# A change to a kernel

A Trainium2 kernel in Tile. Each change is traced through the code before it is run; then its result is given, and at the end why.

## The inputs

From the reference program:

~~~python
D_MODEL = 1024
BATCH = 1
SEQ = 256
DEPTH = 1
CONV_W = D_MODEL
CONV_K = 3
M_HEADS = 8
M_V = D_MODEL
M_DV = M_V // M_HEADS
M_DK = M_DV // 2
M_QK = M_HEADS * M_DK
QK_CONV_K = 4
CHUNK = 64
P_HEADS = 8
N_KEYS = 128
N_EXPERTS = N_KEYS * N_KEYS
P_TOPK = 16
P_DQ = 256
P_DKH = P_DQ // 2
P_BLOCK = 128
EPS = 1e-6
_IN_SIZES = (CONV_W, CONV_W, CONV_W, M_QK, M_QK, M_V, M_V, M_HEADS, M_HEADS, D_MODEL, D_MODEL)
IN_WIDTH = sum(_IN_SIZES)
SPLIT_IDX = tuple(int(s) for s in np.cumsum(_IN_SIZES)[:-1])
HEAD_DIM = 64
N_ATTN_HEADS = 8
ATTN_WIDTH = N_ATTN_HEADS * HEAD_DIM
LRU_WIDTH = D_MODEL - ATTN_WIDTH
N_LRU_BLOCKS = 8
LRU_BLOCK = LRU_WIDTH // N_LRU_BLOCKS
MIX_WIDTH = ATTN_WIDTH + LRU_WIDTH
IN_WIDTH_2 = 3 * ATTN_WIDTH + 2 * LRU_WIDTH
CONV_WIDTH = 4
LRU_C = 8.0
D_FF = 4 * D_MODEL
BLOCK_Q = 128
_drawn_inputs = setup_inputs
def setup_inputs(seed=0):
    out = dict(first_inputs(seed))
    for name, value in second_inputs(seed + 1).items():
        if name != "x":
            out[name + "_2"] = value
    return out
def setup_inputs(seed=0):
    import zlib
    import numpy as np
    out = dict(_drawn_inputs(seed))
    spreads = {}
    factors = {'norm1_pre': 2.814,
     'norm1_post': 3.609,
     'b_igate': 64.0,
     'mh_norm_w': 6.229,
     'norm2_post': 8.0,
     'norm1_g_2': 4.39,
     'conv_b_2': 6.39,
     'b_rg_2': 37.788,
     'b_ig_2': 31.492,
     'q_norm_g_2': 8.0,
     'k_norm_g_2': 8.0,
     'norm2_g_2': 9.342}
    for name, (base, spread) in spreads.items():
        noise = np.random.default_rng([zlib.crc32(name.encode()), seed]).standard_normal(out[name].shape)
        drawn = base * np.exp(spread * noise) if base else spread * noise
        out[name] = __import__('jax').numpy.asarray(drawn.astype(out[name].dtype))
    for name, factor in factors.items():
        out[name] = (out[name] * factor).astype(out[name].dtype)
    return out
~~~

## The kernel

This version passes the check below. Parts that the changes do not touch are left out, as marked.

~~~python
from contextlib import ExitStack
import numpy as np
import concourse.bass as bass
import concourse.tile as tile
from concourse import mybir
from concourse._compat import with_exitstack
F32 = mybir.dt.float32
F32R = mybir.dt.float32r
F16 = mybir.dt.float16
I32 = mybir.dt.int32
U32 = mybir.dt.uint32
AF = mybir.ActivationFunctionType
ALU = mybir.AluOpType
AX = mybir.AxisListType
PSUM = bass.MemoryType.PSUM
D, S, H, NE, TK = 1024, 256, 8, 128, 16
EPS = 1e-6
# ... lines 18 to 26 stand in the diff
F1 = 10
F3 = 2
LB = ('', ())
KO = 3
F2 = 10
KA = 0
KB = 2
NZ, NR, NW, ZR, NX, NY = (7, 1.7, 1.5, 50, 1.05, 1.05)
GROUPS = [(0, 1), (1, 2), (2, 4), (4, 8)]
RUNS = [(a, 16 // (lo + 1)) for lo, hi in GROUPS for a in range(lo, hi)]
NC50 = sum(n for _, n in RUNS) + 8
COLS = {}
_at = 0
for _n, _w in [("n1pre", 8), ("n1post", 8), ("n2pre", 8), ("n2post", 8), ("bada", 48), ("wca", 24), ("wcqk", 32),
               ("mhw", 8), ("n12", 8), ("n22", 8), ("wc2", 16), ("bc2", 4), ("brg", 4), ("big", 4), ("lam", 4),
               ("qg", 1), ("kg", 1), ("bif", 1), ("c", 8)]:
    COLS[_n] = (_at, _w)
    _at += _w
NCOL = _at
CST = {}
NCST = {}
for _t, _l in {"a": [("ident", 128), ("e2", 142), ("sel2", 16)], "b": [("mneg", 128), ("eh", 47), ("dup", 40), ("sel", 8)],
               "c": [("mneg2", 128), ("tri", 128)]}.items():
    _at = 0
    for _n, _w in _l:
        CST[_n] = (_t, _at, _w)
        _at += _w
    NCST[_t] = _at
def constants():
# ... lines 56 to 60 left out
    at("ident")[:] = np.eye(128)
# ... lines 62 to 73 left out
    i16 = np.repeat(np.arange(128), TB)[None, :].repeat(128, 0).astype(np.float16)
    start, size = np.zeros(16), np.zeros(16)
    start[1:8] = np.cumsum([n for _, n in RUNS])[:7]
    start[8:] = sum(n for _, n in RUNS) + np.arange(8)
    size[1:] = np.diff(start)
    pick = np.stack([start, size, np.arange(16)]).repeat(4, 1)[None].repeat(128, 0).astype(np.float16)
    return c, np.ascontiguousarray(i16), pick.reshape(128, 3 * 64)
class Banks:
# ... lines 82 to 84 left out
    def __getitem__(self, at):
        _, j, s = at
        return self.t[j // 2][:, j % 2, s]
@with_exitstack
def body(ctx: ExitStack, tc: tile.TileContext, a: dict):
    nc = tc.nc
    V, A, G, T, SY = nc.vector, nc.scalar, nc.gpsimd, nc.tensor, nc.sync
# ... lines 92 to 103 left out
    col = cp.tile([128, NCOL], F32, name="col")
    epsc = cp.tile([128, 1], F32, name="epsc")
    ones = cp.tile([128, 128], F32, name="ones")
    def C(n, i=None, w=128):
        t, o, ww = CST[n]
        return cst[t][:, o:o + ww] if i is None else cst[t][:, o + i * w:o + i * w + w]
    def K(n, j=0):
        o, _ = COLS[n]
        return col[:, o + j:o + j + 1]
    def KS(n):
        o, w = COLS[n]
        return col[:, o:o + w]
    def load(src):
        raw = sp.tile([128, 2048], F32, tag="raw", name="raw", bufs=3)
        d = SY.dma_start(out=raw, in_=src)
        if len(first) < 3:
            first.append(tc.keep_in_program_order(d))
        return raw
    first = []
    sps = [sp] * 3
    def split(raw, on=V, by=A):
        sps.append(sps.pop(0))
        n = sps.count(sps[0])
        wh = sps[0].tile([128, 1024], F32R, tag="wh", name="wh", bufs=n)
        wl = sps[0].tile([128, 1024], F32R, tag="wl", name="wl", bufs=n)
        by.copy(wh, raw) if by is A else by.tensor_copy(wh, raw)
        last = on.tensor_sub(wl, raw, wh)
        if on is V:
            low_part[:] = [last]
        return wh, wl
    low_part = []
    def chunks(src, blocks, ready=(), late={}, pool_=()):
        at = 0
        for b in blocks:
            raw = ready[b] if b < len(ready) else load(src[b])
            for i in range(2):
                half_ = raw[:, i * 1024:(i + 1) * 1024]
                by, ins = late.get(at, (A, None))
                with tc.issue_after(ins.ins) if ins else ExitStack():
                    made = split(half_, G if at in pool_ else V, by)
                at += 1
                yield made
    def mm3(ps, w, x, start=False, stop=False, skip=False):
        (wh, wl), (xh, xl) = w, x
        n = xl.shape[-1]
        T.matmul(ps, lhsT=wh, rhs=xh, start=start, stop=False, skip_group_check=skip)
        T.matmul(ps[:, :n], lhsT=wh, rhs=xl, start=False, stop=False, skip_group_check=skip)
        return T.matmul(ps, lhsT=wl, rhs=xh, start=False, stop=stop, skip_group_check=skip)
# ... lines 152 to 156 left out
    def wide(ws, out, ps_tile, xh, xl, scale=None):
        ps = [ps_tile() for _ in range(2)]
        for i in range(2):
            wh, wl = next(ws)
# ... lines 161 to 167 left out
        for t in range(2):
            if scale is None:
                o = out(t)
                A.copy(o, ps[t].rearrange("p (a n) -> p a n", n=o.shape[-1]))
            else:
                A.activation(out(t), ps[t], AF.Copy, scale=scale[:, t:t + 1])
    def gemms(pss, ws, xh, xl, n=256, at={}, outer=0):
        for k in range(8):
            for ps, (wh, wl) in zip(pss, ws):
# ... lines 177 to 180 left out
        def low(ps, wl, k):
            return T.matmul(ps, lhsT=wl[:, k * 128:(k + 1) * 128], rhs=xh[:, k, :n], start=False, stop=k == 7)
        for k in range(outer):
# ... lines 184 to 186 left out
            with tc.issue_after(last.ins) if k in at else ExitStack():
                for ps, (_, wl) in zip(pss, ws):
                    last = low(ps, wl, k)
        with tc.issue_after(last.ins):
            for ps, (_, wl) in zip(pss, ws):
                for k in range(outer, 8):
                    last = low(ps, wl, k)
# ... lines 194 to 200 left out
    def acc_tok(acc, *steps, first=False, last=False, then=lambda t, c: None):
        for t in range(2):
            ts_ = slice(t * 128, (t + 1) * 128)
            for c in range(2):
                cs = slice(c * 512, (c + 1) * 512)
                for n, ((wh, wl), (xh, xl)) in enumerate(steps):
                    T.matmul(acc[t][c], lhsT=xh[:, ts_], rhs=wh[:, cs], start=first and n == 0, stop=False)
                    T.matmul(acc[t][c], lhsT=xl[:, ts_], rhs=wh[:, cs], start=False, stop=False)
                    T.matmul(acc[t][c], lhsT=xh[:, ts_], rhs=wl[:, cs], start=False, stop=last and n == len(steps) - 1)
                then(t, c)
    def split_act(hi, lo, src, scale=None):
        if scale is None:
            A.copy(hi, src)
            V.tensor_sub(lo, src, hi)
        else:
            A.activation(hi, src, AF.Copy, scale=scale)
            V.scalar_tensor_tensor(out=lo, in0=src, scalar=scale, in1=hi.bitcast(F32), op0=ALU.mult, op1=ALU.subtract)
    def rsqrt(pool_, ss, scale, eps, n=128):
        s = sp.tile([128, 256], F32, tag="rs", name="rs", bufs=1)
        r = pool_.tile([128, 256], F32, tag="rr", name="rr", bufs=1)
        A.activation(s[:n], ss, AF.Sqrt, bias=eps, scale=scale)
        V.reciprocal(r[:n], s[:n])
        return r
    def table(name):
        tc.keep_in_program_order(A.preload_act_table_set(name))
    def presum(pool_, src, n=8, on=V):
        total = sp.tile([128, 256], F32, tag="rs", name="total", bufs=1)
        A.activation(total, src[:, 0, :], AF.Square)
        for j in range(1, n):
            sq = pool_.tile([128, 256], F32, tag="sq", name="sq", bufs=4)
            A.activation(sq, src[:, j, :], AF.Square)
# ... lines 232 to 234 left out
    def squares(pool_, ps, src, total, n=8):
        T.matmul(ps, lhsT=ones, rhs=total, start=True, stop=n == 8)
        for j in range(n, 8):
            sq = pool_.tile([128, 256], F32, tag="sq", name="sq", bufs=4)
            last = A.activation(sq, src[:, j, :], AF.Square)
            T.matmul(ps, lhsT=ones, rhs=sq, start=False, stop=j == 7)
        return last if n < 8 else None
    def sums(pool_, ps, src, total, n=8):
        last = None
        for j in range(n - 1 if n else 0, 8):
            sq = total
            if j >= n:
                sq = pool_.tile([128, 256], F32, tag="sq", name="sq", bufs=4)
                last = A.activation(sq, src[:, j, :], AF.Square)
            for t in range(2):
                mm = T.matmul(ps[:, 256 + t:257 + t], lhsT=sq[:, t * 128:(t + 1) * 128], rhs=ones[:, 0:1],
                              start=j == max(n - 1, 0) and t == 0, stop=j == 7, skip_group_check=True)
        return last, mm
    def fill(ps, n, after=None):
        with tc.issue_after(after.ins) if after else ExitStack():
            for _ in range(n):
                T.matmul(ps[:, :128], lhsT=ones, rhs=ones, start=True, stop=True)
    def norm(pool_, ps, spare=None, after=None, n=(0, 0)):
        c = pool_.tile([128, 4], F32, tag="rc", name="rc", bufs=1)
        root = A.activation(c[:, 0:2], ps[:, 256:258], AF.Sqrt, bias=epsc, scale=1.0 / D)
# ... lines 260 to 262 left out
        for t in range(2):
            mm = T.matmul(ps[:, t * 128:(t + 1) * 128], lhsT=c[:, 2 + t:3 + t].to_broadcast([128, 128]), rhs=C("ident"),
                          start=t == 0, stop=t == 1, skip_group_check=True)
# ... lines 266 to 268 left out
        return r, mm, root, inv, A.copy(r, ps[:, :256])
    def scaled(src, gain, hh, hl, j):
        A.activation(hh[:, j, :256], src[:, j, :], AF.Copy, scale=gain[:, j:j + 1])
        V.scalar_tensor_tensor(out=hl[:, j, :256], in0=src[:, j, :], scalar=gain[:, j:j + 1],
                               in1=hh[:, j, :256].bitcast(F32), op0=ALU.mult, op1=ALU.subtract)
    def biased(u, bias, hh, hl, j):
        A.activation(hh[:, j, :256], u, AF.Identity, bias=bias[:, j:j + 1])
        return V.scalar_tensor_tensor(out=hl[:, j, :256], in0=u, scalar=bias[:, j:j + 1], in1=hh[:, j, :256].bitcast(F32),
                               op0=ALU.add, op1=ALU.subtract)
    def modulated(pool_, src, r, gain, bias, hh, hl):
        for j in range(8):
            u = pool_.tile([128, 256], F32, tag="u", name="u", bufs=2)
            V.scalar_tensor_tensor(out=u, in0=src[:, j, :], scalar=gain[:, j:j + 1], in1=r, op0=ALU.mult, op1=ALU.mult)
            last = biased(u, bias, hh, hl, j)
        return last
    def norm_tokens(acc, yt, rt):
        def ended(t, c):
# ... lines 286 to 289 left out
            A.activation(rt[:, t, 3:4], rt[:, t, 2:3], AF.Sqrt, bias=epsc, scale=1.0 / D)
            V.reciprocal(rt[:, t, 4:5], rt[:, t, 3:4])
            A.activation(yt[:, t, 0:512], acc[t][0], AF.Copy, scale=rt[:, t, 4:5])
            V.tensor_scalar(out=yt[:, t, 512:1024], in0=acc[t][1], scalar1=rt[:, t, 4:5], scalar2=None, op0=ALU.mult)
        return ended
    def turn_and_add(yt, turned, gain, then, n):
        for t in range(2):
            ts_ = slice(t * 128, (t + 1) * 128)
            for j in range(8):
                T.transpose(turned[t][j // 4][:, j % 4 * 128:j % 4 * 128 + 128], yt[:, t, j * 128:(j + 1) * 128],
                            C("ident"))
            if t == 0:
                fill(mmt(), n)
            for j in range(8):
                V.scalar_tensor_tensor(out=x[:, j, ts_], in0=turned[t][j // 4][:, j % 4 * 128:j % 4 * 128 + 128],
                                       scalar=gain[:, j:j + 1], in1=x[:, j, ts_], op0=ALU.mult, op1=ALU.add)
# ... lines 306 to 308 left out
    def advance(gens, n=1):
        due[0] += n
        for _ in range(int(due[0])):
# ... lines 312 to 336 left out
    ada = cp.tile([128, 48], F32, name="ada")
    prm = cp.tile([128, 32], F32, name="prm")
    lru = cp.tile([128, 17], F32, name="lru")
    def lru_constants(pool_):
        lam = KS("lam")
        sv = pool_.tile([128, 8, 4], F32, name="sv")
        V.scalar_tensor_tensor(out=sv[:, 0, :], in0=lam, scalar=-1.0, in1=lam, op0=ALU.mult, op1=ALU.min)
# ... lines 344 to 355 left out
        V.tensor_scalar(out=sv[:, 7, :], in0=lam, scalar1=-1.0, scalar2=0.0, op0=ALU.mult, op1=ALU.max)
        V.scalar_tensor_tensor(out=sv[:, 7, :], in0=sv[:, 6, :], scalar=2.0, in1=sv[:, 7, :], op0=ALU.mult, op1=ALU.add)
        V.tensor_scalar_mul(lru[:, 0:4], sv[:, 7, :], 2.0)
        V.tensor_scalar_mul(lru[:, 13:17], sv[:, 7, :], -4.0)
        V.tensor_scalar_mul(lru[:, 4:8], KS("brg"), 0.5)
        V.tensor_scalar_mul(lru[:, 8:12], KS("big"), 0.5)
        V.tensor_mul(lru[:, 12:13], K("qg"), K("kg"))
        V.tensor_scalar_mul(lru[:, 12:13], lru[:, 12:13], 0.125)
    with ExitStack() as p1:
        f8 = pool("f8", stack=p1)
        m1 = pool("m1", stack=p1)
        sps.append(pool("sp1", stack=p1))
        crow = m1.tile([128, 1024], F32, name="crow")
        cc = m1.tile([128, 8], F32, name="ccol")
        tc.keep_in_program_order(SY.dma_start(out=cc, in_=a["c"]))
        A.dma_start(out=col, in_=a["cols"])
        A.dma_start(out=cst["a"], in_=a["ca"])
        def slot_of(name, slot, dt=F32):
            return f8.tile([128, 2080], dt, tag=f"s{slot}", name=name)
        def big(name, slot, dt=F32):
            return slot_of(name, slot, dt)[:, :2048].rearrange("p (j n) -> p j n", j=8)
        def product(raw, j):
            scr = m1.tile([128, 1024], F32, tag="adas", name="scr", bufs=1)
            return V.scalar_tensor_tensor(out=scr, in0=raw, scalar=0.5, in1=crow, op0=ALU.mult, op1=ALU.mult,
                                          accum_out=ada[:, j:j + 1])
        def adapt():
            for b in range(16):
                raw = m1.tile([128, 2048], F32, tag="araw", name="araw", bufs=2)
                SY.dma_start(out=raw, in_=a["wada"][8 + b])
                for i in range(2):
                    tc.keep_in_program_order(product(raw[:, i * 1024:(i + 1) * 1024], 16 + 2 * b + i))
                    yield
        bo, _ = COLS["bada"]
        def gains(at, w, out, one):
            V.tensor_add(out, ada[:, at:at + 8], col[:, bo + at:bo + at + 8])
            return V.scalar_tensor_tensor(out=out, in0=out, scalar=one, in1=w, op0=ALU.add, op1=ALU.mult)
        hh, hl = halves()
        pm = ExitStack()
        psl = pool("psl", PSUM, pm)
        def bank(tag, n=512):
            return psl.tile([128, 512], F32, tag=tag, name=tag, bufs=1)[:, :n]
# ... lines 397 to 405 stand in the diff
        A1, B1, one, half, cs, ct = (m1.tile([128, 8], F32, name=n) for n in ("A1", "B1", "one", "half", "cs", "ct"))
        rc = m1.tile([128, 4], F32, tag="rc", name="rc", bufs=1)
# ... lines 408 to 426 stand in the diff
        def load_c(e, _):
            A.activation(ct, cc, AF.Tanh, scale=0.5)
            V.scalar_tensor_tensor(out=cs, in0=ct, scalar=1.0, in1=cc, op0=ALU.add, op1=ALU.mult)
            V.tensor_scalar_add(one, col[:, bo + 8:bo + 16], 1.0)
            V.tensor_mul(one, one, KS("n1pre"))
# ... lines 432 to 451 stand in the diff
                A.activation(sq, x[:, j, :], AF.Square)
                plan(e + 1, sums_of, sq, j)
        def sums_of(sq, j):
            for t in range(2):
                T.matmul(aux[:, 256 + t:257 + t], lhsT=sq[:, t * 128:(t + 1) * 128], rhs=ones[:, 0:1],
                         start=j == 0 and t == 0, stop=j == 7, skip_group_check=True)
        def norm_of():
            A.activation(rc[:, 0:2], aux[:, 256:258], AF.Sqrt, bias=epsc, scale=1.0 / D)
            V.reciprocal(rc[:, 2:4], rc[:, 0:2])
            for t in range(2):
                T.matmul(aux[:, t * 128:(t + 1) * 128], lhsT=rc[:, 2 + t:3 + t].to_broadcast([128, 128]), rhs=C("ident"),
                         start=False, stop=t == 1, skip_group_check=True)
            A.copy(r1, aux[:, :256])
        def load_w(e, n):
            if n == 6:
                raws[3] = sp.tile([128, 2048], F32, tag="raw", name="raw", bufs=3)
            p = halfload(raws[n // 2], a["wqk"][n // 2], n % 2)
            if n < 4:
                sps.append(sps.pop(0))
                nb = sps.count(sps[0])
                wh, wl = (sps[0].tile([128, 1024], F32R, tag=t, name=t, bufs=nb) for t in ("wh", "wl"))
            else:
                t = f8.tile([128, 2080], F32R, tag=f"s{n - 2 if n < 7 else 9}", name="w4")
                wh, wl = t[:, :1024], t[:, 1024:2048]
            A.copy(wh, p)
            ws.append((wh, wl))
            plan(e + 1, lambda: V.tensor_sub(wl, p, wh.bitcast(F32)))
            if n < 7:
# ... lines 480 to 501 stand in the diff
        def normed_of(k):
# ... lines 503 to 518 stand in the diff
        ready_w, ready_s, ready_b = [], [], []
        def first_products(n, k):
            if n is None:
                ready_s.append(k)
                pairs = [(i, k) for i in ready_w]
            else:
                ready_w.append(n)
                pairs = [(n, i) for i in ready_s]
            for n, k in pairs:
                T.matmul(pss[n][:, :256], lhsT=ws[n][0][:, k * 128:(k + 1) * 128], rhs=xh[:, k, :256], start=k == 0,
                         stop=False, skip_group_check=True)
        def last_products(n, k):
            if n is None:
                ready_b.append(k)
                pairs = [(i, k) for i in low]
            else:
                low.append(n)
                pairs = [(n, i) for i in ready_b]
            for n, k in pairs:
                for w_, x_ in ((0, xl), (1, xh)):
# ... lines 539 to 545 stand in the diff
            for f, args in agenda[e]:
                f(*args)
        qz = big("qz", 2)
        G.memset(qz, 0.0)
        bg = []
        bg_ada = [adapt()]
        def later_gains():
            gains(16, KS("n1post"), prm[:, 0:8], 0.0)
            gains(32, KS("n2pre"), prm[:, 8:16], 1.0)
            V.tensor_add(prm[:, 16:24], ada[:, 24:32], col[:, bo + 24:bo + 32])
            return gains(40, KS("n2post"), prm[:, 24:32], 0.0)
        kk = big("kk", 3)
        def conv(src, taps, w, out, j):
            A.activation(out, src[:, 0:256], AF.Copy, scale=w(0, j))
            for i in range(1, taps):
                V.scalar_tensor_tensor(out=out, in0=src[:, i:i + 256], scalar=w(i, j), in1=out, op0=ALU.mult,
                                       op1=ALU.add)
        def unit_qk(ps, j):
            pad = m1.tile([128, 259], F32, tag="pad", name="pad", bufs=2)
            V.memset(pad[:, 0:3], 0.0)
            if j < 7:
                V.tensor_reduce(out=B1[:, j:j + 1], in_=ps[:, 256:258], axis=AX.X, op=ALU.add)
                V.tensor_mul(pad[:, 3:259], ps[:, :256], r1)
                A.activation(pad[:, 3:259], pad[:, 3:259], AF.Identity, bias=B1[:, j:j + 1])
            else:
                A.copy(pad[:, 3:259], ps)
            y = m1.tile([128, 256], F32, tag="cv", name="cv", bufs=2)
            conv(pad, 4, lambda i, j: K("wcqk", 8 * i + j), y, j)
            t = m1.tile([128, 256], F32, tag="cvt", name="cvt", bufs=2)
            A.activation(t, y, AF.Tanh, scale=0.5)
            if j < 4:
                for i in range(2):
                    s_ = slice(64 * i, 64 * i + 64)
                    V.scalar_tensor_tensor(out=qz[s_, 2 * j + i, :], in0=t[s_], scalar=1.0, in1=y[s_], op0=ALU.add,
                                           op1=ALU.mult)
            else:
                V.scalar_tensor_tensor(out=kk[:, j - 4, :], in0=t, scalar=1.0, in1=y, op0=ALU.add, op1=ALU.mult)
        floor = m1.tile([40, 256], F32, name="floor")
        negm = m1.tile([40, 256], F32R, name="negm")
        selr = m1.tile([40, 8], F32R, name="selr")
        def spread_row(row, h):
            ps = bct()
            T.matmul(ps, lhsT=selr[:, h:h + 1].to_broadcast([40, 128]), rhs=row, start=True, stop=True)
            return ps
        def parts(out, src, at):
            n = out.shape[0]
            A.copy(out, src)
            V.tensor_sub(out[at:], src[at:n], out[at:].bitcast(F32))
        acol = m1.tile([128, 2, 2, 8], F32, name="acol")
        rw = m1.tile([128, 5, 256], F32, name="rw")
        def gates(wif):
            wifh, wifl = (m1.tile([128, 8, 72], F32R, name=n) for n in ("wifh", "wifl"))
            A.copy(selr, C("sel")[:40])
            split_act(wifh, wifl, wif)
            pif = bank("num", 256)
            for k in range(8):
                mm3(pif[:72], (wifh[:, k, :], wifl[:, k, :]), (hh[:, k, :256], hl[:, k, :256]), start=k == 0, stop=k == 7)
            V.tensor_scalar(out=rw[:72, 0, :], in0=pif[:72], scalar1=K("bif")[:72], scalar2=None, op0=ALU.add)
            f = rw[64:72]
            V.scalar_tensor_tensor(out=f[:, 1, :], in0=f[:, 0, :], scalar=-1.0, in1=f[:, 0, :], op0=ALU.mult, op1=ALU.min)
            A.activation(f[:, 2, :], f[:, 1, :], AF.Exp)
            A.activation(f[:, 3, :], f[:, 2, :], AF.Ln, bias=1.0)
# ... lines 608 to 610 left out
            T.matmul(pf[:40], lhsT=C("dup")[64:72], rhs=f[:, 4, :], start=True, stop=True)
            g = rw[:40]
            V.tensor_copy(g[:, 1, :], pf[:40])
            onesr = ones[:40, 0:1].to_broadcast([40, 256])
            V.tensor_tensor_scan(out=g[:, 2, :], data0=onesr, data1=g[:, 1, :], initial=0.0, op0=ALU.mult, op1=ALU.add)
            V.tensor_sub(g[:, 3, :], g[:, 0, :], g[:, 2, :])
            V.tensor_tensor_scan(out=g[:, 4, :], data0=onesr, data1=g[:, 3, :], initial=0.0, op0=ALU.mult, op1=ALU.max)
            V.tensor_add(g[:, 1, :], g[:, 2, :], g[:, 4, :])
            A.activation(floor, g[:, 1, :], AF.Exp, scale=-1.0)
# ... lines 620 to 622 left out
            for t in range(2):
                T.transpose(pt[:, 8 * t:8 * t + 8], g[:8, 3, t * 128:(t + 1) * 128], C("ident")[:8, :8])
                T.transpose(pt[:, 16 + 8 * t:24 + 8 * t], floor[:8, t * 128:(t + 1) * 128], C("ident")[:8, :8])
            V.tensor_copy(acol, pt[:, :32].rearrange("p (i t h) -> p i t h", i=2, t=2))
        v = slot_of("v", 4).rearrange("p (t h n) -> p t h n", t=2, h=8)
        V.memset(v[:, :, :, 128:130], 1.0)
        cv = chunks(a["wv"], range(4), pool_=PV)
        cst["b"] = m1.tile([128, NCST["b"]], F32, name="cb")
        for t in ORD2.split():
            n = int(t[1])
            if t[0] == "l":
                wif = m1.tile([128, 8, 72], F32, name="wif")
                tc.keep_in_program_order(SY.dma_start(out=wif, in_=a["wif"].rearrange("p (k n) -> p k n", k=8)))
                SY.dma_start(out=cst["b"], in_=a["cb"])
            elif t[0] == "q":
                pss.append(mmt())
                gemm(pss[-1], ws[7], hh, hl)
            elif t[0] == "u":
                unit_qk(pss[n], n)
# ... lines 642 to 645 left out
        num_, sto = big("num", 5).rearrange("p (t j) n -> p t (j n)", t=2), big("sto", 9)
        dv = m1.tile([128, 4, 8, 2], F32, name="dv")
        def head(h):
            sc = bank("sc", 384)
            kj = kk[:, h // 2, :]
            T.matmul(sc[:, 0:256], lhsT=kj[:, 0:128], rhs=qz[:, h, :], start=True, stop=True)
            T.matmul(sc[:, 256:384], lhsT=kj[:, 128:256], rhs=qz[:, h, 128:256], start=True, stop=True)
            nb = spread_row(negm, h)
            yield
            w = m1.tile([128, 384], F32, tag="mw", name="mw", bufs=2)
            V.scalar_tensor_tensor(out=w[:, 0:128], in0=nb[:, 0:128], scalar=acol[:, 0, 0, h:h + 1], in1=C("mneg"),
                                   op0=ALU.add, op1=ALU.add)
            V.scalar_tensor_tensor(out=w[:, 256:384], in0=nb[:, 128:256], scalar=acol[:, 0, 1, h:h + 1], in1=C("mneg"),
                                   op0=ALU.add, op1=ALU.add)
            V.tensor_scalar(out=w[:, 128:256], in0=nb[:, 128:256], scalar1=acol[:, 0, 0, h:h + 1], scalar2=None,
                            op0=ALU.add)
            A.activation(w, w, AF.Exp)
            yield
            V.scalar_tensor_tensor(out=w, in0=sc, scalar=0.03125, in1=w, op0=ALU.mult, op1=ALU.mult)
            yield
            num = bank("num").rearrange("p (t n) -> p t n", t=2)
            for t, i in ((0, 0), (1, 0), (1, 1)):
                T.matmul(num[:, t, :130], lhsT=w[:, (t + i) * 128:(t + i + 1) * 128], rhs=v[:, i, h, :],
                         start=t == 0, stop=(t, i) != (1, 0), skip_group_check=True)
            yield
            d = dv[:, :, h, :]
            A.activation(d[:, 0, :], num[:, :, 128], AF.Abs)
            V.tensor_max(d[:, 0, :], d[:, 0, :], acol[:, 1, :, h])
            V.scalar_tensor_tensor(out=d[:, 0, :], in0=d[:, 0, :], scalar=EPS * 128.0, in1=d[:, 0, :], op0=ALU.mult,
                                   op1=ALU.mult)
            sq = m1.tile([128, 256], F32, tag="sq", name="sq", bufs=4)
            for t in range(2):
                A.activation(sq[:, :128], num[:, t, :128], AF.Square, accum_out=d[:, 1, t:t + 1])
            A.copy(num_[:, :, h * 128:(h + 1) * 128], num[:, :, :128])
# ... lines 680 to 686 left out
        for j in range(8):
            pc = mmt()
            gemm(pc, next(cw), hh, hl)
            cc = m1.tile([128, 256], F32, tag="cc", name="cc", bufs=2)
            A.copy(cc, pc)
# ... lines 692 to 694 left out
            pad = m1.tile([128, 259], F32, tag="pad", name="pad", bufs=2)
            V.memset(pad[:, 0:2], 0.0)
            V.tensor_mul(pad[:, 2:258], px, cc)
            y = m1.tile([128, 256], F32, tag="cv", name="cv", bufs=2)
# ... lines 699 to 704 left out
            if j in ORD3:
                unit_qk(pss[ORD3[j]], ORD3[j])
            advance(bg, 2)
            advance(bg_ada, 2)
        for j, w in enumerate(chunks(a["wo"], range(4))):
            ps = mmt()
            gemm(ps, w, hh, hl)
            A.activation(sto[:, j, :], ps, AF.Tanh, scale=0.5)
# ... lines 713 to 717 left out
        A.activation(dv[:, 2], dv[:, 2], AF.Sqrt, scale=4.0 / 128.0)
        V.reciprocal(dv[:, 3], dv[:, 2])
        tga, tgm = big("tga", 2), big("tgm", 3)
        for j, w in enumerate(chunks(a["wga"], range(4))):
            ps = mmt()
            gemm(ps, w, hh, hl)
            A.activation(tga[:, j, :], ps, AF.Tanh, scale=0.5)
            advance(bg_ada)
        ymh, yml = big("ymh", 4, F32R), big("yml", 8, F32R)
        def normed():
            for h in range(8):
                ps = bct()
                for t in range(2):
                    n = num_[:, t, h * 128:(h + 1) * 128]
                    A.activation(n, n, AF.Copy, scale=dv[:, 3, h, t:t + 1])
                    T.transpose(ps[:, t * 128:(t + 1) * 128], n, C("ident"))
                u = m1.tile([128, 256], F32, tag="u", name="u", bufs=2)
                V.scalar_tensor_tensor(out=u, in0=sto[:, h, :], scalar=1.0, in1=ps, op0=ALU.add, op1=ALU.mult)
# ... lines 736 to 738 left out
        for j, w in enumerate(chunks(a["wgm"], range(4))):
            ps = mmt()
            gemm(ps, w, hh, hl)
            last = A.activation(tgm[:, j, :], ps, AF.Tanh, scale=0.5)
# ... lines 743 to 784 left out
    with ExitStack() as p2:
# ... lines 786 to 793 left out
        pss = [mmt(258), gt()[:, :258], gt()[:, :258], mmt(258)]
        ss2 = pacc.tile([128, 512], F32, tag="acc0", name="ss2")[:, :258]
        r2 = []
        gemms(pss, wq, hh, hl, 258, at={KA: lambda: sums(m2, ss2, x, total2, 6)[1],
                                              KB: lambda: (r2.append(norm(m2, ss2)), r2[0][1])[1]}, outer=KO)
        r2 = r2[0][0]
        made = modulated(m2, x, r2, prm[:, 8:16], prm[:, 16:24], hh, hl)
        h2h, h2l = hh, hl
        io16 = m2.tile([128, 128, TB], F16, name="io16")
        A.dma_start(out=io16, in_=a["io16"].rearrange("p (i t) -> p i t", t=TB))
# ... lines 804 to 810 left out
        def z_chunk(i, w, ps=None):
            s_ = i // 32
            if s_ not in zt:
                zt[s_] = zq[s_ % 3].tile([128, 32, 256], F32, tag=f"z{s_ % 3}", name="z")
# ... lines 815 to 821 left out
        def route(t, hq, st):
            sc = st
# ... lines 824 to 899 left out
        A.dma_start(out=pick, in_=a["pick"].rearrange("p (c a h) -> p c a h", c=3, a=16))
# ... lines 901 to 905 left out
        A.dma_start(out=sk, in_=a["sk"].rearrange("p (h n) -> p h n", h=16))
# ... lines 907 to 1057 left out
    with ExitStack() as p3:
# ... lines 1059 to 1069 left out
        A.dma_start(out=cst["c"], in_=a["cc"])
        selr = m3.tile([104, 16, 64], F32R, name="selr")
        wg = m3.tile([128, 2, 4, 128], F32, name="wg")
        A.dma_start(out=wg, in_=a["wg"].rearrange("p (g j n) -> p g j n", g=2, j=4))
# ... lines 1074 to 1083 left out
        pss, ws = [mmt(), mmt(), pz.tile([128, 512], F32, tag="o", name="mm3", bufs=1)[:, :256],
# ... lines 1085 to 1091 left out
        V.tensor_scalar(out=e2, in0=ssx[:104], scalar1=EPS / D, scalar2=EPS * EPS, op0=ALU.mult, op1=ALU.add)
# ... lines 1093 to 1114 left out
        def row_norms():
            for j in range(8):
                row_sums(j)
            V.scalar_tensor_tensor(out=rr, in0=rows, scalar=1.0 / 64, in1=e2, op0=ALU.mult, op1=ALU.add)
            A.activation(rr, rr, AF.Sqrt)
            V.reciprocal(rr, rr)
            A.copy(selr, C("sel2")[:104, :, None].to_broadcast([104, 16, 64]))
            A.copy(rp_, rr)
# ... lines 1123 to 1129 left out
        def gates_of(*js):
# ... lines 1131 to 1136 left out
            for pg, j in zip(pgs, js):
                for g_, dst in ((0, tr), (1, ti_)):
                    A.activation(dst[:, j, :], pg[:, g_, :], AF.Tanh, scale=0.5,
                                 bias=lru[:, 4 + 4 * g_ + j:5 + 4 * g_ + j])
                A.activation(av[:, j, :], tr[:, j, :], AF.Exp, scale=lru[:, 13 + j:14 + j], bias=lru[:, 13 + j:14 + j])
                last = A.activation(tr[:, j, :], tr[:, j, :], AF.Tanh, scale=lru[:, j:j + 1], bias=lru[:, j:j + 1])
                V.scalar_tensor_tensor(out=u2[:, j, :], in0=ti_[:, j, :], scalar=1.0, in1=u2[:, j, :], op0=ALU.add,
                                       op1=ALU.mult)
                V.scalar_tensor_tensor(out=u2[:, j, :], in0=av[:, j, :], scalar=1.0, in1=u2[:, j, :], op0=ALU.add,
                                       op1=ALU.mult)
# ... lines 1147 to 1149 left out
        for j in range(4):
# ... lines 1151 to 1158 left out
            A.activation(u2[:, j, :], pad[:, 0:256], AF.Identity, scale=K("wc2", j), bias=K("bc2", j))
            for i in range(1, 4):
                V.scalar_tensor_tensor(out=u2[:, j, :], in0=pad[:, i:i + 256], scalar=K("wc2", 4 * i + j),
                                       in1=u2[:, j, :], op0=ALU.mult, op1=ALU.add)
        gl = big("gl", F32, 4)
        for j in range(4):
            ps = mmt()
            gemm(ps, next(cx), hh, hl)
            if j == 1:
                last = gates_of(2, 3)
                with tc.issue_after(last.ins):
                    last = A.activation(tr, tr, AF.Sqrt, scale=0.25)
            V.tensor_mul(gl[:, j, :], ps, r3)
            rb = spread_head(j)
            for i in range(2):
                s_ = slice(64 * i, 64 * i + 64)
                V.scalar_tensor_tensor(out=q2[s_, 2 * j + i, :], in0=qk[s_, j, :], scalar=lru[s_, 12:13],
                                       in1=rb[s_], op0=ALU.mult, op1=ALU.mult)
# ... lines 1177 to 1185 left out
        def recurrence():
            for j in range(4):
                V.tensor_mul(u2[:, j, :], u2[:, j, :], tr[:, j, :])
                V.tensor_tensor_scan(out=u2[:, j, :], data0=av[:, j, :], data1=u2[:, j, :], initial=0.0, op0=ALU.mult,
                                     op1=ALU.add)
# ... lines 1191 to 1193 left out
        def scores():
            for h in range(8):
# ... lines 1196 to 1201 left out
                V.tensor_tensor(out=zs[:, 0:3:2, :], in0=zc3[:, 0:3:2, :],
                                in1=C("mneg2")[:, None, :].to_broadcast([128, 2, 128]), op=ALU.add)
                A.copy(zs[:, 1, :], zc3[:, 1, :])
                A.activation(e, zs, AF.Abs)
                with tc.issue_after(last.ins):
                    A.activation(e, e, AF.Exp, scale=-1.0)
                    A.activation(e, e, AF.Ln, bias=1.0)
                V.scalar_tensor_tensor(out=e, in0=zs, scalar=0.0, in1=e, op0=ALU.max, op1=ALU.add)
                yield
        def attention():
            for h0 in range(0, 8, 2):
                Rs = [mmt(384).rearrange("p (c t) -> p c t", c=3) for _ in range(2)]
                for h, R in zip((h0, h0 + 1), Rs):
                    e = e8[:, h]
                    T.matmul(R[:, 0:2, :], lhsT=C("tri"), rhs=e[:, 0:2, :], start=True, stop=False)
                    T.matmul(R[:, 1, :], lhsT=ones, rhs=e[:, 2, :], start=False, stop=True)
                    T.matmul(R[:, 2, :], lhsT=C("tri"), rhs=e[:, 2, :], start=True, stop=True)
                for h, R in zip((h0, h0 + 1), Rs):
                    V.tensor_sub(zs8[:, h], zs8[:, h], R)
# ... lines 1221 to 1250 left out
        for j in range(8):
            V.tensor_add(x[:, j, :], x[:, j, :], acc[:, j, :])
            scaled(x, KS("n22"), hh, hl, j)
        acc = [[pacc.tile([128, 512], F32, tag=f"acc{2 * t + c}", name="acc") for c in range(2)] for t in range(2)]
        xt = zs8.rearrange("p h c t -> p (h c t)")[:, :2048].rearrange("p (t n) -> p t n", t=2)
        def turn(i):
            t, q = divmod(i, 4)
            pt = pz.tile([128, 512], F32, tag=("o", "zr")[i % 2], name="pt", bufs=1)
            for k in range(2):
                T.transpose(pt[:, k * 128:(k + 1) * 128], x[:, 2 * q + k, t * 128:(t + 1) * 128], C("ident"))
            A.copy(xt[:, t, q * 256:(q + 1) * 256], pt[:, :256])
        cu, cd = chunks(a["wup"], range(16)), chunks(a["wdn"], range(16))
        pss, ws = [mmt(), mmt(), pz.tile([128, 512], F32, tag="o", name="mm3", bufs=1)[:, :256],
                   pz.tile([128, 512], F32, tag="zr", name="mm4", bufs=1)[:, :256]], [next(cu) for _ in range(4)]
        fill(pss[3], F3)
        gemms(pss, ws, hh, hl)
        mid = []
        for n in range(32):
            if n < 4:
                ps = pss[n]
# ... lines 1271 to 1276 left out
            mid.append((m3.tile([128, 256], F32R, tag="mh", name="mh", bufs=3),
# ... lines 1278 to 1284 left out
            if n == 8:
# ... lines 1286 to 1288 left out
                V.tensor_scalar(out=r4, in0=ssx[:, 256:258], scalar1=1.0 / D, scalar2=EPS, op0=ALU.mult, op1=ALU.add)
# ... lines 1290 to 1292 left out
        def finish(t, c):
            for h in range(2):
                at = slice(c * 512 + h * 256, c * 512 + h * 256 + 256)
                V.scalar_tensor_tensor(out=xt[:, t, at], in0=acc[t][c][:, h * 256:h * 256 + 256], scalar=r4[:, t:t + 1],
                                       in1=xt[:, t, at], op0=ALU.mult, op1=ALU.add)
                if h or (t, c) == (1, 1):
                    at = slice(at.start if (t, c) == (1, 1) else c * 512, at.stop)
                    SY.dma_start(out=a["out"].rearrange("p (t n) -> p t n", t=2)[:, t, at], in_=xt[:, t, at])
        acc_tok(acc, *[(next(cd), mid[k]) for k in (30, 31)], last=True, then=finish)
def layout(x, c, w_ada, b_ada, norm1_pre, norm1_post, w_in, conv_a_w, conv_qk_w, b_igate, b_fgate, mh_norm_w,
           w_branch_a, w_branch_m, w_out, norm2_pre, norm2_post, peer_wq, peer_subkeys, peer_u, peer_v, norm1_g_2,
           w_in_2, conv_w_2, conv_b_2, w_rg_2, b_rg_2, w_ig_2, b_ig_2, lru_lambda_2, q_norm_g_2, k_norm_g_2, w_out_2,
           norm2_g_2, w_up_2, w_down_2):
    n = lambda v: np.asarray(v)
    ca = np.ascontiguousarray
    def feat(v):
        v = n(v).reshape(-1, 128)
        return v.T
    def colchunks(w, starts):
        w3 = w.reshape(8, 128, -1)
        blk = [np.stack([w3[:, :, s:s + 128] for s in starts[i:i + 2]], 0) for i in range(0, len(starts), 2)]
        return ca(np.stack(blk, 0).transpose(0, 3, 1, 2, 4)).reshape(len(blk), 128, 2048)
    def wide(w, c0, nb):
        w3 = w.reshape(8, 128, -1)[:, :, c0:c0 + 256 * nb].reshape(8, 128, nb, 256)
        return ca(w3.transpose(2, 1, 0, 3)).reshape(nb, 128, 2048)
    def rows(w):
        nb = w.shape[0] // 256
        return ca(w.reshape(nb, 2, 128, 1024).transpose(0, 2, 1, 3)).reshape(nb, 128, 2048)
    r = {}
# ... lines 1322 to 1329 stand in the diff
        cols[:, o:o + w] = v
    put("c", feat(c))
    put("n1pre", feat(norm1_pre)), put("n1post", feat(norm1_post))
    put("n2pre", feat(norm2_pre)), put("n2post", feat(norm2_post))
    put("bada", feat(b_ada)), put("wca", feat(conv_a_w)), put("wcqk", feat(conv_qk_w)), put("mhw", feat(mh_norm_w))
    put("n12", feat(norm1_g_2)), put("n22", feat(norm2_g_2)), put("wc2", feat(conv_w_2)), put("bc2", feat(conv_b_2))
    put("brg", feat(b_rg_2)), put("big", feat(b_ig_2)), put("lam", feat(lru_lambda_2))
    put("qg", np.concatenate([n(q_norm_g_2)[0]] * 2)[:, None]), put("kg", np.concatenate([n(k_norm_g_2)[0]] * 2)[:, None])
    o = COLS["bif"][0]
    cols[0:8, o], cols[32:40, o], cols[64:72, o] = n(b_igate)[0], n(b_igate)[0], n(b_fgate)[0]
    r["cols"] = cols
    w = n(w_in)[0]
    c128 = lambda s, k: [s + 128 * i for i in range(k)]
    r["wqk"] = colchunks(w, c128(3072, 8))
    r["wv"] = wide(w, 4096, 4)
    r["wcxb"] = colchunks(w, [s + 128 * j for j in range(8) for s in (0, 2048, 1024)])
    r["wo"] = colchunks(w, c128(5120, 8))
    wif = np.zeros((128, 8, 72), np.float32)
    w3 = w.reshape(8, 128, -1).transpose(1, 0, 2)
    wif[:, :, 0:8] = wif[:, :, 32:40] = w3[:, :, 6144:6152]
    wif[:, :, 64:72] = w3[:, :, 6152:6160]
    r["wif"] = wif.reshape(128, 576)
    r["wga"] = colchunks(w, c128(6160, 8))
    r["wgm"] = colchunks(w, c128(7184, 8))
    r["wba"] = colchunks(n(w_branch_a)[0], c128(0, 8))
    r["wbm"] = colchunks(n(w_branch_m)[0], c128(0, 8))
    r["wout"] = rows(n(w_out)[0])
    r["wq"] = colchunks(n(peer_wq)[0], c128(0, 16))
    r["sk"] = ca(n(peer_subkeys)[0].reshape(16, 128, 128).transpose(2, 0, 1)).reshape(128, 2048)
    u = n(peer_u)[0].reshape(128, 64, 2, 8, 128)
    r["uT"] = ca(u.transpose(1, 4, 2, 3, 0)).reshape(64, 128, 2048)
    r["ev"] = ca(n(peer_v)[0].reshape(128, 64, 2048).transpose(1, 0, 2))
    w = n(w_in_2)[0]
    r["wqk2"] = colchunks(w, c128(0, 8))
    r["wv2"] = wide(w, 1024, 2)
    r["wxg"] = colchunks(w, c128(1536, 8))
# ... lines 1366 to 1371 left out
    r["wg"] = wg.reshape(128, 1024)
    order = [4, 5, 6, 7, 0, 1, 2, 3]
    r["wout2"] = rows(n(w_out_2)[0].reshape(8, 128, 1024)[order].reshape(1024, 1024))
    r["wup"] = colchunks(n(w_up_2)[0], c128(0, 32))
# ... lines 1376 to 1379 left out
def kernel(**inputs):
# ... lines 1381 to 1394 left out
    o = r.results[0]["out_0_dram"].reshape(128, 2, 1024)
    return np.ascontiguousarray(o.transpose(1, 0, 2)).reshape(1, 256, 1024)
~~~

## The check

Each version is built for the chip and then run in the instruction-level simulator with its race detector on. The run must end, and the outputs must be finite and agree with the reference within bounds. A version can fail by a data race, a semaphore race, a deadlock, NaN or inf, wrong values, a read of memory that it has not written, or a refusal by the build. The simulator fills memory that was never written with NaN and refuses most reads of bytes that still belong to an earlier tile. Tile gives a tile its slot at its first write; tiles of one tag take their slots in the order in which the code first writes them, while other ready work may be reordered; a deadlock over slots is found when the kernel is built.

## Change 1, to the kernel above

~~~diff
--- before.py
+++ after.py
@@ -18,9 +18,9 @@
 NEG = -1e30
 GS = 2.0 ** 14
 TB = 8
-ORD = "C S0 X0 S1 X1 W0 S2 S3 W1 S4 W2 S5 W3 S6 S7 B0 W4 B1 W5 B2 W6 B3 B4 B5 B6 B7 W7"
+ORD = "C S0 X0 R S1 X1 S2 W0 S3 S4 W1 S5 S6 W2 S7 W3 B0 B1 W4 B2 W5 B3 W6 B4 B5 B6 B7 W7"
 ORD2 = "u0 u1 q7 v0 u4 v1 l0 u7 u2 v2 g0 v3"
-NS = 5
+BY_PE = "S0 S2 S4 S6 B0 B1".split()
 ORD3 = {0: 5, 2: 6, 4: 3}
 F0 = 6
 PV = ()
@@ -397,9 +397,8 @@
         def bct():
             return bank("bc", 256)
         pss = [pmm.tile([128, 512], F32, tag="mm", name="mm", bufs=2)[:, :258] for _ in range(2)]
-        rows2 = [bank(t) for t in ("den", "ssq")]
         scl = bank("psb")
-        pss += [bank("sc", 258), rows2[0][:, :258], bank("num", 258), rows2[1][:, :258], scl[:, :258]]
+        pss += [bank(t, 258) for t in ("sc", "den", "num", "ssq")] + [scl[:, :258]]
         aux = bank("bc")
         xh, xl = (slot_of(n, i, F32R)[:, :2064].rearrange("p (j n) -> p j n", j=8) for n, i in (("xh", 6), ("xl", 7)))
         u = big("u", 5)
@@ -408,19 +407,37 @@
         r1 = m1.tile([128, 256], F32, name="r1")
         raws = [sp.tile([128, 2048], F32, tag="raw", name="raw", bufs=3) for _ in range(3)]
         raws.append(None)
-        stage, ws, done, low = {}, [], [], []
+        stage, ws, low = [], [], []
         def halfload(raw, src, i):
             h_ = slice(i * 1024, (i + 1) * 1024)
             tc.keep_in_program_order(SY.dma_start(out=raw[:, h_], in_=src[:, h_]))
             return raw[:, h_]
-        def adaload(src, t, n):
-            b = (t, n // 2)
-            if n % 2 == 0:
-                if b in (("S", 0), ("S", 3), ("B", 2)):
-                    stage[b] = slot_of("araw", 8)[:, :2048]
-                else:
-                    stage[b] = m1.tile([128, 2048], F32, tag="araw", name="araw", bufs=2)
-            return halfload(stage[b], src[n // 2], n % 2)
+        def adaload(t, n):
+            if len(stage) % 2 == 0:
+                made = slot_of("araw", 8)[:, :2048] if len(stage) in (0, 6, 12) else \
+                    m1.tile([128, 2048], F32, tag="araw", name="araw", bufs=2)
+            else:
+                made = stage[-1]
+            stage.append(made)
+            if f"{t}{n}" in BY_PE:
+                i, src = BY_PE.index(f"{t}{n}"), a["wsc"]
+            else:
+                i, src = n, a["wada"][4:] if t == "S" else a["wada"]
+            raw = made[:, len(stage) % 2 * 1024:len(stage) % 2 * 1024 + 1024]
+            tc.keep_in_program_order(SY.dma_start(out=raw, in_=src[i // 2, :, i % 2 * 1024:i % 2 * 1024 + 1024]))
+            return raw
+        def ada_block(t, k):
+            raw = adaload(t, k)
+            if f"{t}{k}" not in BY_PE:
+                j = k + (8 if t == "S" else 0)
+                tc.keep_in_program_order(product(raw, j))
+                return ada[:, j:j + 1], 1.0
+            i = BY_PE.index(f"{t}{k}")
+            ps = scl[:, 128 * (i % 4):128 * (i % 4) + 128]
+            for i in range(8):
+                T.matmul(ps, lhsT=raw[:, i * 128:(i + 1) * 128], rhs=cs[:, i:i + 1].to_broadcast([128, 128]),
+                         start=i == 0, stop=i == 7, skip_group_check=True)
+            return ps[:, 0:1], 0.5
         agenda = {}
         def plan(at, f, *args):
             agenda.setdefault(at, []).append((f, args))
@@ -432,20 +449,18 @@
             V.tensor_scalar_mul(half, KS("n1pre"), 0.5)
             for n in range(F0):
                 T.matmul(scl[:, :128], lhsT=ones, rhs=ones, start=True, stop=True)
-            plan(6, row_of_c)
-        def row_of_c():
-            for i in range(2):
-                for k in range(4):
-                    T.matmul(rows2[i][:, k * 128:(k + 1) * 128], lhsT=cs[:, 4 * i + k:4 * i + k + 1].to_broadcast([128, 128]),
-                             rhs=C("ident"), start=k == 0, stop=k == 3, skip_group_check=True)
-                A.copy(crow[:, i * 512:(i + 1) * 512], rows2[i])
+        def load_row(e, _):
+            tc.keep_in_program_order(SY.dma_start(out=crow, in_=a["crow"]))
+            scr = m1.tile([128, 1024], F32, tag="adas", name="tc", bufs=1)
+            A.activation(scr, crow, AF.Tanh, scale=0.5)
+            V.scalar_tensor_tensor(out=crow, in0=scr, scalar=1.0, in1=crow, op0=ALU.add, op1=ALU.mult)
         def load_x(e, n):
             js = slice(4 * n, 4 * n + 4)
             tc.keep_in_program_order(SY.dma_start(out=x[:, js, :], in_=a["xT"].rearrange("p (j t) -> p j t", j=8)[:, js, :]))
             for i in range(2):
-                plan(e + 3 + i, squares_of, e + 3 + i, 4 * n + 2 * i)
+                plan(9 + 4 * n + 2 * i, squares_of, 9 + 4 * n + 2 * i, 4 * n + 2 * i)
             if n:
-                plan(e + 7, norm_of)
+                plan(17, norm_of)
         def squares_of(e, j0):
             for j in range(j0, j0 + 2):
                 sq = m1.tile([128, 256], F32, tag="sq", name="sq", bufs=4)
@@ -480,22 +495,11 @@
                 plan(e + 1, first_products, n, None)
                 plan(e + 2, last_products, n, None)
         def load_scale(e, k):
-            if k >= NS:
-                tc.keep_in_program_order(product(adaload(a["wada"][4:], "S", k), 8 + k))
-                plan(e + 1, gain_of, k)
-                plan(e + 2, first_products, None, k)
-                plan(max(e + 3, 13), normed_of, k)
-                return
-            raw = adaload(a["wsc"], "S", k)
-            for i in range(8):
-                T.matmul(scl[:, 128 * (k % 4):128 * (k % 4) + 128], lhsT=raw[:, i * 128:(i + 1) * 128],
-                         rhs=cs[:, i:i + 1].to_broadcast([128, 128]), start=i == 0, stop=i == 7, skip_group_check=True)
-            plan(e + 1, gain_of, k)
-            plan(max(e + 3, 13), normed_of, k)
+            plan(e + 1, gain_of, k, *ada_block("S", k))
+            plan(max(e + 3, 18), normed_of, k)
             plan(e + 2, first_products, None, k)
-        def gain_of(k):
-            by_pe = scl[:, 128 * (k % 4):128 * (k % 4) + 1], half
-            s_, w_ = by_pe if k < NS else (ada[:, 8 + k:9 + k], KS("n1pre"))
+        def gain_of(k, s_, factor):
+            w_ = half if factor == 0.5 else KS("n1pre")
             V.scalar_tensor_tensor(out=A1[:, k:k + 1], in0=s_, scalar=w_[:, k:k + 1], in1=one[:, k:k + 1], op0=ALU.mult,
                                    op1=ALU.add)
             scaled(x, A1, xh, xl, k)
@@ -503,16 +507,17 @@
             V.scalar_tensor_tensor(out=u[:, k, :], in0=x[:, k, :], scalar=A1[:, k:k + 1], in1=r1, op0=ALU.mult,
                                    op1=ALU.mult)
         def load_shift(e, k):
-            product(adaload(a["wada"], "B", k), k)
-            plan(e + 1, shift_of, k)
+            plan(e + 1, shift_of, k, *ada_block("B", k))
             plan(e + 2, last_products, None, k)
-        def shift_of(k):
-            V.tensor_add(B1[:, k:k + 1], ada[:, k:k + 1], col[:, bo + k:bo + k + 1])
+            plan(e + 3, high_of, k)
+        def shift_of(k, s_, factor):
+            A.activation(B1[:, k:k + 1], s_, AF.Identity, scale=factor, bias=col[:, bo + k:bo + k + 1])
             A.copy(xh[:, k, 256:257], B1[:, k:k + 1])
             V.tensor_sub(xh[:, k, 257:258], B1[:, k:k + 1], xh[:, k, 256:257].bitcast(F32))
             A.copy(xl[:, k, 256:258], xh[:, k, 256:258])
+            plan(len(ORD.split()) + 2, low_of, k)
+        def high_of(k):
             A.activation(hh[:, k, :256], u[:, k, :], AF.Identity, bias=B1[:, k:k + 1])
-            plan(len(ORD.split()) + 2, low_of, k)
         def low_of(k):
             V.scalar_tensor_tensor(out=hl[:, k, :256], in0=u[:, k, :], scalar=B1[:, k:k + 1],
                                    in1=hh[:, k, :256].bitcast(F32), op0=ALU.add, op1=ALU.subtract)
@@ -539,7 +544,7 @@
                     T.matmul(pss[n], lhsT=ws[n][w_][:, k * 128:(k + 1) * 128], rhs=x_[:, k, :], start=False,
                              stop=k == 7 and w_ == 1, skip_group_check=True)
         for e, t in enumerate(ORD.split()):
-            {"X": load_x, "C": load_c, "W": load_w, "S": load_scale, "B": load_shift}[t[0]](e, int(t[1:] or 0))
+            {"X": load_x, "C": load_c, "R": load_row, "W": load_w, "S": load_scale, "B": load_shift}[t[0]](e, int(t[1:] or 0))
             for f, args in agenda.pop(e, ()):
                 f(*args)
         for e in sorted(agenda):
@@ -1322,8 +1327,8 @@
     r["xT"] = ca(n(x)[0].reshape(256, 8, 128).transpose(2, 1, 0)).reshape(128, 2048)
     w = n(w_ada)[0]
     r["wada"] = ca(w.reshape(1024, 24, 2, 128).transpose(1, 3, 2, 0)).reshape(24, 128, 2048)
-    r["c"] = feat(c)
-    r["wsc"] = colchunks(w, [1024 + 128 * i for i in range(6)])
+    r["c"], r["crow"] = feat(c), n(c).reshape(1, 1024).repeat(128, 0)
+    r["wsc"] = colchunks(w, [1024 * (t[0] == "S") + 128 * int(t[1:]) for t in BY_PE])
     cols = np.zeros((128, NCOL), np.float32)
     def put(name, v):
         o, w = COLS[name]
~~~

### Trace

1. Hunks in order.
   - ORD gains `R` and is reordered; `NS` is replaced by `BY_PE` (S0 S2 S4 S6 B0 B1).
   - `rows2` is dropped; `pss` now names banks sc, den, num, ssq, psb directly.
   - `stage` becomes a list, with a new `adaload` and `ada_block` (tag "araw", f8 slot 8, `scl`).
   - `row_of_c` is replaced by `load_row` (`crow` by DMA, tag "adas"); squares move to events 9 to 15 and the norm to 17.
   - `load_scale`, `gain_of`, `load_shift`, `shift_of` are rewritten; `high_of` is new.
   - The dispatch gains "R"; the host adds `crow` and new `wsc` columns.

2. Event numbers: C0 S0=1 X0=2 R=3 S1=4 X1=5 S2=6 W0=7 S3=8 S4=9 W1=10 S5=11 S6=12 W2=13 S7=14 W3=15 B0=16 B1=17 W4=18 B2=19 W5=20 B3=21 W6=22 B4=23 B5=24 B6=25 B7=26 W7=27. There are 28 entries, so `low_of` lands at 30. The set of S, B, W and X tokens is complete.

3. PSUM banks. Old `pss` was mm, mm, sc, den, num, ssq, psb; the new list gives the same order, since rows2[0] was den and rows2[1] was ssq. With aux on "bc" this is still eight banks. No printed line uses `rows2`, `done` or `NS` afterwards.

4. Does `adaload` place both halves and free its slots? The call order is S0..S7, B0..B7, indices 0..15. Index 0: length 0 is even, so a new slot-8 tile is made; after the append the length is 1, offset 1024. Index 1 reuses `stage[-1]`, length 2, offset 0. The halves are disjoint and are swapped consistently, because the same slice is returned.
   New tiles arise at 0, 6, 12 (slot 8) and 2, 4, 8, 10, 14 (araw, two slots). Index 6 (S6, event 12) needs S0's matmuls and S1's product finished, both emitted by event 4. Index 8 (B0, event 16) needs S2 and S3, emitted by event 8. Index 12 (B4, event 23) needs S6 and S7, emitted by event 14. Index 14 (B6) reuses the tile of B0/B1, consumed at 16 and 17. No kept-in-order DMA waits for a later instruction, so no slot cycle appears.

5. Is `crow` written before the first product? `load_row` runs at event 3; the first product is S1 at event 4. Its scratch takes tag "adas" with one slot, same shape as `product`'s. The scratch is written by `A.activation(scr, crow, AF.Tanh, scale=0.5)`, last read by the following vector instruction, and then freed. The result is (1+tanh(c/2))·c, that is 2·silu(c). The product's `scalar=0.5` restores silu. Host `crow` is c in natural order on 128 rows, matching `wada`'s innermost axis of 1024 inputs. S0 does not need `crow`; it uses `cs` from event 0. Whether the wrapper passes every key of `r` is in omitted lines.

6. The PE path. `wsc` has six starts, so three blocks of two, each `[128, 2, 8, 128]`; the start for "S0" is 1024, for "B1" it is 128. Index i=4 (B0) reads block 2, half 0. In the matmul, `raw[:, i*128:...]` is input chunk i and `cs[:, i:i+1]` is chunk i of c, so the product is 2·(silu·W); factor 0.5 corrects it. The loop rebinds `i`, but `ps` was computed before it. Stationary and moving operands are both F32 in SBUF, and the output is 128 fp32 columns in one bank.

7. Columns of `scl`: S0 0–127, S2 128–255, S4 256–383, S6 384–511, B0 0–127, B1 128–255. Could a later `start` spoil an earlier result? The Trainium skill's PSUM page states that first_mm clears bits, not data, and each group's eight matmuls are issued before the next begins. S0's data is read by `gain_of` at event 2, before B0 rewrites it at 16. The dependence tracking per bank orders PE writes against the vector and scalar readers, as two engines on one bank would otherwise collide.

8. `scl` is also `pss[6]`. W6's first products come at event 23, with `start=k==0` on columns 0:256. The last side reader is `shift_of` for B1 at event 18. Columns 256:258 still hold S4's value; are they accumulated onto? The k=0 start clears the whole bank's bits, so the first `last_products` matmul, `start=False`, at event 24 overwrites them. This closes.

9. `gain_of`: for PE blocks `half` is 0.5·n1pre; for products `KS("n1pre")` applies to finished ada. Both add `one`. S0's gain at event 2 reads `x[:, 0, :]`; `load_x` for X0 runs first in that same event. S4's gain at 10 follows X1 at 5. Products use `ada[:, 8+k]`, and `a["wada"][4:]` block n//2 starts at column 1024, so they agree.

10. `shift_of` on the scalar engine reads PSUM or SBUF `[128,1]`, with immediate scale 0.5 or 1.0 and a per-partition bias from `col`. The Trainium skill's ScalarE page gives out = func(scale·in + bias), so PE blocks yield 0.5·2·silu·W + b and product blocks ada + b. Unwritten `ada[:, 0:2]` and the even scale columns have no printed reader: `later_gains` starts at 16.

11. Norm timing. Squares for j=0,1 run at 9, sums at 10; j=2,3 at 11 and 12; 4,5 at 13 and 14; 6,7 at 15 and 16. `norm_of` at 17 then reads complete sums. Two "sq" tiles per event fit four slots. `aux` has no other writer between, so j=0's start leaves columns 0:256 clear for the `start=False` row broadcast. `normed_of` is at max(e+3, 18): S7 at 14 gives 18, so all eight read `r1` after 17.

12. `high_of` reads `u[:, k]` and B1: B0 at 19, after normed at 18 and shift at 17. B7: shift at 27, last products at 28, high at 29, low at 30. The tail loop iterates `sorted(agenda)`, taken after event 27; keys 28, 29 and 30 already exist by then, `shift_of` of B7 having planned 30 inside event 27. Nothing run in the tail plans a new key. `unit_qk` overwrites B1 only afterwards.

13. Product order. `ready_s` fills at events 3, 6, 8, 10, 11, 13, 14, 16 in order 0..7, so k=0 is always the first matmul of each W bank. W0 becomes ready at 8; W6 at 23 sees all eight. At event 8, S2's and W0's calls each cover pairs from the two lists once. Last products begin at 18 (B0), after W0..W3's first products (8, 11, 14, 16) and all scale blocks. W4 is first at 19 and last at 20, W5 at 21 and 22, W6 at 23 and 24. The final pair k=7 at 28 carries `stop`. `xh[:, k, 256:258]` and `xl[:, k, 256:258]` are written by `shift_of` one event before their use.

14. Space: no new SBUF tag is created; `crow`, "adas" and "araw" existed. New keep-in-order marks on B products follow their DMAs in program order.

15. No fault was found. The riskiest new access is B0/B1 sharing `scl` with `pss[6]`; it closes by `start=k==0` at event 23 after the readers at 17 and 18. The remaining doubt is the omitted wrapper lines and low-level builder checks. The forecast is a pass.

Verdict before the run: it passes the check (chance of passing: 86 in 100).

### Result

The version passed the check. It also gave the right result on a Trainium2 chip.

## Why change 1 passed

A near version read memory that it had not written, or went out of bounds:

~~~text
RuntimeError: Attempt to read data for sbuf tensor x_71 (id: 10) accessed memory that's uninitialized
~~~

From that version to this one:

~~~diff
--- before.py
+++ after.py
@@ -19,5 +19,5 @@
 GS = 2.0 ** 14
 TB = 8
-ORD = "C S0 R X0 S1 X1 S2 W0 S3 S4 W1 S5 S6 W2 S7 W3 B0 B1 W4 B2 W5 B3 W6 B4 B5 B6 B7 W7"
+ORD = "C S0 X0 R S1 X1 S2 W0 S3 S4 W1 S5 S6 W2 S7 W3 B0 B1 W4 B2 W5 B3 W6 B4 B5 B6 B7 W7"
 ORD2 = "u0 u1 q7 v0 u4 v1 l0 u7 u2 v2 g0 v3"
 BY_PE = "S0 S2 S4 S6 B0 B1".split()
@@ -510,4 +510,5 @@
             plan(e + 1, shift_of, k, *ada_block("B", k))
             plan(e + 2, last_products, None, k)
+            plan(e + 3, high_of, k)
         def shift_of(k, s_, factor):
             A.activation(B1[:, k:k + 1], s_, AF.Identity, scale=factor, bias=col[:, bo + k:bo + k + 1])
@@ -515,6 +516,7 @@
             V.tensor_sub(xh[:, k, 257:258], B1[:, k:k + 1], xh[:, k, 256:257].bitcast(F32))
             A.copy(xl[:, k, 256:258], xh[:, k, 256:258])
+            plan(len(ORD.split()) + 2, low_of, k)
+        def high_of(k):
             A.activation(hh[:, k, :256], u[:, k, :], AF.Identity, bias=B1[:, k:k + 1])
-            plan(len(ORD.split()) + 2, low_of, k)
         def low_of(k):
             V.scalar_tensor_tensor(out=hl[:, k, :256], in0=u[:, k, :], scalar=B1[:, k:k + 1],
~~~

The easiest place to break is the read of `x` by the first scale block. `load_scale` plans `gain_of` at `e + 1`, and `gain_of` ends in `scaled(x, A1, xh, xl, k)`, which reads `x[:, k, :]`. S0 is entry 1, so the gain runs at event 2. In the passing `ORD`, "C S0 X0 R", X0 is entry 2, and the loop calls the loader before it empties that event's agenda, so the DMA of `x[:, 0:4, :]` is traced first.

The near version has "C S0 R X0". X0 becomes entry 3 while the gain stays at event 2, so `x[:, 0, :]` is read with no writer yet traced. The message names `x_71` as uninitialized; the reader is likely that gain. Deciding rule: the code fixes trace order, and Tile tracks dependences on earlier accesses only.

The near version holds a second early read, not run to. Its `shift_of` read `u[:, k, :]` for B0 at event 17, while `normed_of` writes it at 18. The passing version moves that activation into `high_of` at `e + 3`, event 19, after both `u` and `B1`.

The trace in hindsight. Step 9 decided it: "`load_x` for X0 runs first in that same event", with S0's gain also at event 2. Step 12 closed the other risk with `high_of` at 19 after `normed_of` at 18. Recounted, the 28 events, the `adaload` indices, the `scl` columns and the `agenda` keys agree with the code. Steps 5 and 15 left the omitted wrapper lines and builder checks open; the passing run settles that `crow` reaches the kernel and that the build accepts it. The chip result was also right.

To carry over. When loads and planned uses share one event schedule, recompute for every reordered token the event of its first consumer, and check that the producer is traced earlier or earlier within that event.
